# A change to a kernel

A Trainium2 kernel in raw Bass. Each change is traced through the code before it is run; then its result is given, and at the end why.

## The inputs

From the reference program:

~~~python
D_MODEL = 1024
BATCH = 1
SEQ = 512
DEPTH = 1
HEAD_DIM = 64
N_HEADS_NSA = 8
N_KV_NSA = 2
G_NSA = N_HEADS_NSA // N_KV_NSA
N_HEADS_SWA = 8
N_KV_SWA = 2
G_SWA = N_HEADS_SWA // N_KV_SWA
D_NSA = N_HEADS_NSA * HEAD_DIM
D_SWA = N_HEADS_SWA * HEAD_DIM
D_MIX = D_NSA + D_SWA
N_HEADS_TOTAL = N_HEADS_NSA + N_HEADS_SWA
KV_NSA = N_KV_NSA * HEAD_DIM
KV_SWA = N_KV_SWA * HEAD_DIM
N_NSA_BRANCHES = 3
IN_SPLITS = (D_NSA,) + (KV_NSA,) * (2 * N_NSA_BRANCHES) + (N_HEADS_NSA * N_NSA_BRANCHES, D_SWA, KV_SWA, KV_SWA)
N_IN = sum(IN_SPLITS)
CMP_LEN = 32
CMP_STRIDE = 16
CMP_HIDDEN = 256
SEL_LEN = 64
SEL_TOPK = 16
SEL_CHUNK = 64
NSA_WINDOW = 512
SWA_WINDOW = 128
BLOCK_Q = 128
N_EXPERTS = 16
N_GROUPS = 4
EXPERTS_PER_GROUP = N_EXPERTS // N_GROUPS
TOP_K = 2
D_EXPERT = 512
EPS = 1e-6
NEG_INF = -1e30
ATTN_SCALE = HEAD_DIM ** -0.5
kernel_name = 'hybrid_nsa_swa_sink_grouped_moe_adaln'
~~~

The reference program's inputs, by name, type and shape:

~~~text
x: float32 [1, 512, 1024]
c: float32 [1, 1024]
w_router: float32 [1024, 16]
ada_w: float32 [1, 1024, 6144]
ada_b: float32 [1, 6144]
norm1_g: float32 [1, 1024]
norm2_g: float32 [1, 1024]
w_in: float32 [1, 1024, 2072]
w_out: float32 [1, 1024, 1024]
nsa_q_gain: float32 [1, 64]
nsa_k_gain: float32 [1, 3, 64]
cmp_pos_k: float32 [1, 32, 64]
cmp_pos_v: float32 [1, 32, 64]
cmp_w1_k: float32 [1, 2048, 256]
cmp_w2_k: float32 [1, 256, 64]
cmp_w1_v: float32 [1, 2048, 256]
cmp_w2_v: float32 [1, 256, 64]
swa_q_gain: float32 [1, 64]
swa_k_gain: float32 [1, 64]
swa_sinks: float32 [1, 8]
beta_nsa: float32 [1, 512]
beta_swa: float32 [1, 512]
moe_w1: float32 [1, 16, 1024, 512]
moe_w3: float32 [1, 16, 1024, 512]
moe_w2: float32 [1, 16, 512, 1024]
~~~

## The kernel

This version passes the check below. Parts that the changes do not touch are left out, as marked.

~~~python
from contextlib import ExitStack
import concourse.bass as bass
from concourse import mybir
ALU = mybir.AluOpType
ACT = mybir.ActivationFunctionType
AX = mybir.AxisListType
F32 = mybir.dt.float32
BF16 = mybir.dt.bfloat16
I32 = mybir.dt.int32
U32 = mybir.dt.uint32
P = 128
T, D = 512, 1024
TT = T // P
KD = D // P
DH = 64
HN, HS, KV = 8, 8, 2
GQ = HN // KV
NK = 32
CMP_LEN, CMP_STRIDE, CMP_HID = 32, 16, 256
NC = (T - CMP_LEN) // CMP_STRIDE + 1
SWA_WINDOW = 128
NE, NG, EPG, DE = 16, 4, 4, 512
EPS = 1e-6
NEG = -1e30
ROUND = 2.0 ** 23
CHUNK = 4096
C_QN, C_KC, C_VC, C_KSL, C_VSL, C_KW, C_VW, C_GATE, C_QS, C_KS, C_VS = (
    0, 512, 640, 768, 896, 1024, 1152, 1280, 1304, 1816, 1944)
N_IN = 2072
W_GROUPS = [(0, 512), (512, 512), (1024, 280), (1304, 512), (1816, 256)]
R_QN, R_QS, R_KSL, R_KW, R_KS, N_R = 0, 8, 16, 18, 20, 22
NSA_UNITS = [[(3, 0, 0, 512, 0)], [(3, 1, 0, 512, 0)],
             [(0, 0, 0, 128, 0), (2, 0, 128, 384, 0)], [(0, 1, 0, 128, 0), (2, 1, 128, 384, 0)],
             [(1, 0, 0, 256, 0), (1, 1, 256, 256, 0)]]
SWA_UNITS = [[(0, 2, 0, 128, 0), (1, 2, 128, 256, 0)], [(2, 2, 0, 256, 128), (3, 2, 256, 256, 256)]]
NU, SU = len(NSA_UNITS), len(SWA_UNITS)
N_UNITS = GQ * (NU + SU)
SWA_SLOT = (0, 2, 3, 4)
BT = 32
NT = P // BT
HB, DN = DE // NT, D // NT
MIN_BLOCKS = 2
MAXB = (2 * T) // BT + MIN_BLOCKS * NE
N_ROWS = -(-(MAXB + 2) * BT // P) * P
def decoder_layer(nc, x, c, w_router, ada_w, ada_b, norm1_g, norm2_g, w_in, w_out, nsa_q_gain, nsa_k_gain,
# ... lines 46 to 48 left out
    slopes_nsa = [2.0 ** (-8.0 * (h + 1) / (HN + HS)) for h in range(HS, HN + HS)]
    ctx = ExitStack()
    with ctx:
        def sb(name, shape, dt=F32):
            return ctx.enter_context(nc.sbuf_tensor(name, shape, dt))
        def sem(name):
            return ctx.enter_context(nc.semaphore(name))
# ... lines 56 to 87 left out
        def view(at, *shape):
            n = 1
            for d in shape:
                n *= d
            v = att[:, at[0]:at[0] + n]
            at[0] += n
            if len(shape) == 2:
                v = v.rearrange("p (a b) -> p a b", a=shape[0])
            if len(shape) == 3:
                v = v.rearrange("p (a b c) -> p a b c", a=shape[0], b=shape[1])
            return v
        at = [0]
        probs = view(at, 3, 2, T)
        probsT = view(at, 2, 2, T)
        assert at[0] <= 5120
        khat = att[:, 0:3 * TT * P].rearrange("p (n i c) -> p n i c", n=3, i=TT)
# ... lines 104 to 129 left out
        nmax = sb("nmax", [P, 3, 2, 2])
        sums = sb("sums", [P, 3, 2, 2])
        fac = sb("fac", [P, 2, 2])
        esink = sb("esink", [P, 3, 2, 2])
        kcss = sb("kcss", [P, 4])
        cmp_w1 = ring[:, 0, 0:CMP_LEN * CMP_HID].rearrange("p (l n) -> p l n", l=CMP_LEN)
        cmp_w2 = ring[:, 0, 8192:8192 + 4 * DH].rearrange("p (a n) -> p a n", a=4)
        w_out_sb = ring[:, 0, 0:KD * D].rearrange("p (k n) -> p k n", k=KD)
        sqf = norm_x[:, :, :].rearrange("p i n -> p (i n)")
        gsm = att[:, 4096:4096 + (NE + 1) * NE].rearrange("p (e f) -> p e f", e=NE + 1)
        o_tmp = att[:, 3072:4096].rearrange("p (b n) -> p b n", b=2)
        junk2 = att[:, 4096:5120]
        at = [5120]
        aff, first, second, gate, cand, aff2 = [view(at, TT, NE) for _ in range(6)]
        top1, top2, gscore, gsel, gcand = [view(at, TT, NG) for _ in range(5)]
        orstd = view(at, 2 * TT)
        ssq2, rstd2, lmax, lsum, gmax, wsum = [view(at, TT) for _ in range(6)]
        descend = view(at, EPG)
        cmax4 = view(at, TT, NG)
        tri16 = view(at, NE + 1, NE)
        gsf = view(at, NE + 3)
        nb = view(at, NE)
        posf = view(at, 2 * TT)
        wab = view(at, 2 * TT)
        assert at[0] <= 6144
        mcount = sb("mcount", [P, TT * NE], BF16)
        tri_b = sb("tri_b", [P, P], BF16)
        ones_b = sb("ones_b", [P, P], BF16)
        zeros_f = sb("zeros_f", [P, 2 * P])
        idx = sb("idx", [P, 2 * TT], U32)
        block_start = sb("block_start", [1, NE + 3], I32)
        blkbuf = featT[:, :, :].rearrange("p k n -> p (k n)")
        xg = blkbuf[0:BT, 0:D]
        xgT = blkbuf[:, D:D + KD * BT].rearrange("p (k n) -> p k n", k=KD)
        silu = blkbuf[:, 2 * D:2 * D + HB]
        hmid = blkbuf[:, 2 * D + HB:2 * D + 2 * HB]
        hT = blkbuf[:, 2 * D + 2 * HB:2 * D + 2 * HB + P]
        y_sb = [blkbuf[:, 3 * D + n * DN:3 * D + (n + 1) * DN] for n in range(2)]
        y_last = [blkbuf[:, 3 * D + (2 + n) * DN:3 * D + (3 + n) * DN] for n in range(2)]
        yab = ring[:, :, 0:TT * D].rearrange("p b (i n) -> p b i n", i=TT)
        xs = nc.dram_tensor("expert_rows", (N_ROWS, D), F32, kind="Internal").ap()
        wr = sb("wr", [P, KD, NE])
        SLOT = (3, 0, 6)
        def chunk_of(slot, m, k):
            c = SLOT[slot] + m
            return pool_sb[:, c * CHUNK:(c + 1) * CHUNK].rearrange("p (k n) -> p k n", k=k)
        exp_w13 = [pool_sb[:, c * CHUNK:(c + 2) * CHUNK].rearrange("p (m k n) -> p m k n", m=2, k=KD) for c in SLOT]
        exp_w2 = [chunk_of(slot, 2, NT) for slot in range(3)]
        S2 = [ctx.enter_context(nc.psum_tensor(f"score{i}", [P, 2, 512], F32)) for i in range(2)]
        banks = [S2[0][:, 0, :], S2[0][:, 1, :], S2[1][:, 0, :], S2[1][:, 1, :]]
        banks += [ctx.enter_context(nc.psum_tensor(f"bank{i}", [P, 512], F32))[:, :] for i in range(4, 8)]
        s_small = sem("s_small")
        s_x = sem("s_x")
        s_ada_b = sem("s_ada_b")
        s_ada_b2 = sem("s_ada_b2")
        s_ada_w = [sem(f"s_ada_w{i}") for i in range(3)]
        s_win = [sem(f"s_win{i}") for i in range(3)]
        s_const = sem("s_const")
        s_acc0 = sem("s_acc0")
        s_small_t = sem("s_small_t")
        s_cols = sem("s_cols")
        s_ada_used = sem("s_ada_used")
        s_mod = sem("s_mod")
        s_modc = sem("s_modc")
        s_ssq = sem("s_ssq")
        s_nx = sem("s_nx")
        s_ms = sem("s_ms")
        s_rs = sem("s_rs")
        s_tr = sem("s_tr")
        s_u_a = sem("s_u_a")
        s_u_v = sem("s_u_v")
        s_sinks = sem("s_sinks")
        s_pad = sem("s_pad")
        n_o = sem("n_o")
        w_o = sem("w_o")
        s_pj = sem("s_pj")
        s_pje_a = sem("s_pje_a")
        s_pje_v = sem("s_pje_v")
        s_act = sem("s_act")
        s_dve = sem("s_dve")
        s_ce = sem("s_ce")
        s_out = sem("s_out")
        s_gp = sem("s_gp")
        s_sq = sem("s_sq")
        s_hred = sem("s_hred")
        s_hms = sem("s_hms")
        s_hrs = sem("s_hrs")
        s_hrs_q = sem("s_hrs_q")
        s_gexp = sem("s_gexp")
        s_khat = sem("s_khat")
        s_kt = sem("s_kt")
        s_kT = sem("s_kT")
        s_zt = sem("s_zt")
        s_zT = sem("s_zT")
        s_blk = sem("s_blk")
        s_hid = sem("s_hid")
        s_gelu = sem("s_gelu")
        s_hidt = sem("s_hidt")
        s_hidT = sem("s_hidT")
        s_kcv = sem("s_kcv")
        s_kcc = sem("s_kcc")
# ... lines 231 to 245 left out
        a_p = sem("a_p")
        a_d = sem("a_d")
        a_t = sem("a_t")
        a_ev_a = sem("a_ev_a")
        a_ev_v = sem("a_ev_v")
        a_pv = sem("a_pv")
        a_chain = sem("a_chain")
# ... lines 253 to 267 left out
        r_sq = sem("r_sq")
        r_ms = sem("r_ms")
        r_rs = sem("r_rs")
        r_xh = sem("r_xh")
        r_tr = sem("r_tr")
        r_ev_a = sem("r_ev_a")
        r_ev_v = sem("r_ev_v")
        r_lg = sem("r_lg")
        r_lm = sem("r_lm")
        r_ex = sem("r_ex")
        r_chain = sem("r_chain")
        e_w13 = [sem(f"e_w13_{b}") for b in range(3)]
        e_w2 = [sem(f"e_w2_{b}") for b in range(3)]
        o_fin = sem("o_fin")
        r_cnt = sem("r_cnt")
        r_rank = sem("r_rank")
        t_gs = sem("t_gs")
        t_idx = sem("t_idx")
        t_const = sem("t_const")
        t_zero = sem("t_zero")
        s_rows = sem("s_rows")
        s_ys = [sem(f"s_ys{n}") for n in range(2)]
        s_scat = sem("s_scat")
        s_xg = sem("s_xg")
        m_h1 = sem("m_h1")
        m_si = sem("m_si")
        m_h = sem("m_h")
        m_xt = sem("m_xt")
        m_xa = sem("m_xa")
        m_xv = sem("m_xv")
        m_ht = sem("m_ht")
        m_hT = sem("m_hT")
        m_y = sem("m_y")
        m_ye = sem("m_ye")
        c_g = [sem(f"c_g{i}") for i in range(TT)]
        out_t = out[0].rearrange("(i p) d -> p i d", p=P)
        x_t = x[0].rearrange("(i p) d -> p i d", p=P)
        ada_t = ada_w[0].rearrange("(k p) n -> k p n", p=P)
        win_t = w_in[0].rearrange("(k p) n -> p k n", p=P)
        KSRC = [(C_KSL, R_KSL, 2), (C_KW, R_KW, 3), (C_KS, R_KS, 5)]
        V_COL = {0: C_VSL, 1: C_VW, 2: C_VS}
        def unit_of(u):
            if u < GQ * NU:
                return u // NU, u % NU, NSA_UNITS[u % NU]
            i, j = (u - GQ * NU) // SU, (u - GQ * NU) % SU
            return GQ + i, j, SWA_UNITS[j]
        def slope_of(t, b):
            return slopes_nsa[b * GQ + t] if t < GQ else slopes_swa[b * GQ + t - GQ]
        def slot_of(t):
            return t % 2 if t < GQ else SWA_SLOT[t - GQ]
        def width(segs):
            return segs[-1][2] + segs[-1][3]
        def sq_heads(at0, nh):
            return sqf[:, at0:at0 + TT * nh * DH].rearrange("p (i h d) -> p i h d", i=TT, h=nh)
        block = ctx.enter_context(nc.Block())
        N_ZERO = N_ROWS // P
        def blocks_of(eng, e):
            lo = eng.value_load(block_start[0:1, bass.ds(e, 1)], min_val=0, max_val=MAXB - MIN_BLOCKS)
            hi = eng.value_load(block_start[0:1, bass.ds(e + 1, 1)], min_val=MIN_BLOCKS, max_val=MAXB)
            return lo, hi
        def all_blocks(eng):
            return eng.value_load(block_start[0:1, NE:NE + 1], min_val=MIN_BLOCKS * NE, max_val=MAXB)
        def block_pairs(eng):
            return eng.value_load(block_start[0:1, NE + 1:NE + 2], min_val=MIN_BLOCKS * NE // 2, max_val=MAXB // 2)
        N_SMALL = 16 * (9 + 12)
        @block.sync
        def _(sp):
            sp.dma_start(vrow[0:8, :], c.rearrange("a (r n) -> (a r) n", n=P)).then_inc(s_small, 16)
            sp.dma_start(x_sb[:], x_t).then_inc(s_x, 16)
            sp.dma_start(vrow[8:16, :], norm1_g.rearrange("a (r n) -> (a r) n", n=P)).then_inc(s_small, 16)
            sp.dma_start(vrow[16:24, :], norm2_g.rearrange("a (r n) -> (a r) n", n=P)).then_inc(s_small, 16)
            for b in range(2):
                half = slice(b * GQ * DH, (b + 1) * GQ * DH)
                sp.dma_start(vrow[24:28, b * DH:(b + 1) * DH], beta_nsa[0, half].rearrange("(i d) -> i d", d=DH)).then_inc(s_small, 16)
                sp.dma_start(vrow[28:32, b * DH:(b + 1) * DH], beta_swa[0, half].rearrange("(i d) -> i d", d=DH)).then_inc(s_small, 16)
            for n, pos in enumerate((cmp_pos_k, cmp_pos_v)):
                sp.dma_start(pos_row[:, n * P:(n + 1) * P], pos[0].rearrange("(l b) d -> l (b d)", b=2)).then_inc(s_small, 16)
            def load_ada(n):
                g, k = n // KD, n % KD
                if n >= 3:
                    sp.wait_ge(s_ada_used, n - 2)
                sp.dma_start(stage[:, n % 3, :], ada_t[k, :, g * 2048:(g + 1) * 2048]).then_inc(s_ada_w[n % 3], 16)
            for n in range(3):
                load_ada(n)
            for n in range(3, KD):
                load_ada(n)
            for g, (c0, w) in enumerate(W_GROUPS[:3]):
                if g == 1:
                    sp.wait_ge(s_win[0], 16)
                sp.dma_start(w_stage[:, g, :, 0:w], win_t[:, :, c0:c0 + w]).then_inc(s_win[g], 16)
            for n in range(KD, 3 * KD):
                load_ada(n)
            sp.wait_ge(s_pj, 5 * TT)
            for n, (w1, w2) in enumerate(((cmp_w1_k, cmp_w2_k), (cmp_w1_v, cmp_w2_v))):
                sp.dma_start(cmp_w1[:, n * CMP_LEN // 2:(n + 1) * CMP_LEN // 2, :], w1[0].rearrange("(l p) n -> p l n", p=P)).then_inc(s_cw, 16)
                sp.dma_start(cmp_w2[:, 2 * n:2 * n + 2, :], w2[0].rearrange("(b p) n -> p b n", p=P)).then_inc(s_cw, 16)
            sp.dma_start(wr[:], w_router.rearrange("(k p) n -> p k n", p=P)).then_inc(s_wr, 16)
            sp.wait_ge(t_zero, 1)
            for g in range(N_ZERO):
                sp.dma_start(xs[g * P:(g + 1) * P, :].rearrange("p (a n) -> p a n", n=2 * P),
                             zeros_f[:].unsqueeze(1).broadcast_to([P, D // (2 * P), 2 * P])).then_inc(s_rows, 16)
# ... lines 369 to 373 left out
            MOE_W = (moe_w1, moe_w3, moe_w2)
            def load_matrix(e, m):
                done = e_w2[e % 3] if m == 2 else e_w13[e % 3]
                sp.dma_start(chunk_of(e % 3, m, DE // P if m == 2 else KD),
                             MOE_W[m][0, e].rearrange("(k p) n -> p k n", p=P)).then_inc(done, 16)
            load_matrix(1, 2)
# ... lines 380 to 403 left out
        def _(act):
            def step(ins):
                step.n += 1
                ins.then_inc(s_act, 1)
                act.wait_ge(s_act, step.n)
# ... lines 409 to 427 left out
            for g, (c0, n) in enumerate(W_GROUPS):
                for i in range(1, TT, 2):
                    act.wait_ge(s_pj, g * TT + i + 1)
                    nc.scalar.activation(proj[:, i, c0:c0 + n], banks[4 + i][:, 0:n], ACT.Copy).then_inc(s_pje_a, 1)
                act.wait_ge(s_pje_v, 2 * (g + 1))
                act.wait_ge(s_pje_a, 2 * (g + 1))
# ... lines 434 to 443 left out
            for n in range(4):
                act.wait_ge(s_zt, n + 1)
                nc.scalar.activation(zT[0:DH, n, :], banks[2 + n][0:DH, :], ACT.Copy)
                nc.scalar.activation(zT[DH:P, n, 0:T - 1], banks[2 + n][DH:P, 1:T], ACT.Copy).then_inc(s_zT, 1)
            for n in range(3):
                act.wait_ge(s_kt, n + 1)
                nc.scalar.activation(kT[:, n, :], banks[n % 2], ACT.Copy,
                                     scale=gain_col[:, KSRC[n][2]:KSRC[n][2] + 1]).then_inc(s_kT, 1)
            act.wait_ge(s_hid, 1)
            for n in range(2):
                nc.scalar.activation(hid[0:KV * NC, n * CMP_HID:(n + 1) * CMP_HID], banks[4 + n][0:KV * NC, 0:CMP_HID],
                                     ACT.Gelu_apprx_tanh).then_inc(s_gelu, 1)
            act.wait_ge(s_hidt, 1)
            nc.scalar.activation(hidT[:], banks[6][:, 0:4 * KV * NC], ACT.Copy).then_inc(s_hidT, 1)
            act.wait_ge(s_kcc, 1)
            for v in range(KV):
                nc.scalar.activation(scr[0:NC, :], kc[0:NC, v, :], ACT.Square, accum_out=kcss[0:NC, v:v + 1]).then_inc(s_kcsq, 1)
                act.wait_ge(s_kcsq, v + 1)
            act.wait_ge(s_kct, 1)
            act.wait_ge(s_pad, 1)
            for b in range(2):
                half = slice(b * DH, (b + 1) * DH)
                m = nc.scalar.activation(kcBD[half, b * NK:b * NK + NC], banks[6][half, 0:NC], ACT.Copy, scale=gain_col[half, 1:2])
            m.then_inc(s_kcT, 1)
            def queries_T(t):
                act.wait_ge(a_qt, t + 1)
                gain = 0 if t < GQ else 4
                Y = banks[6 + (t if t < GQ else GQ) % 2]
                nc.scalar.activation(qT[:, slot_of(t), :], Y, ACT.Copy, scale=gain_col[:, gain:gain + 1]).then_inc(a_qT, 1)
            def out_T(t):
                last = NU * (t + 1) if t < GQ else GQ * NU + SU * (t - GQ + 1)
                act.wait_ge(a_pv, last)
                O = banks[6 + t % 2]
                nc.scalar.activation(squares[:, t, :], O, ACT.Square)
                nc.scalar.activation(featT[:, t, :], O, ACT.Copy, scale=vcol[:, 24 + t:25 + t]).then_inc(n_o if t < GQ else w_o, 1)
            def exps(u):
                t, j, segs = unit_of(u)
                act.wait_ge(a_m, u + 1)
                for b in range(2):
                    for n, (q, r, off, w, k0) in enumerate(segs):
                        p = probs[:, u % 3, b, off:off + w]
                        m = nc.scalar.activation(p, p, ACT.Exp, scale=-1.0, bias=nmax[:, u % 3, b, n:n + 1],
                                                 accum_out=sums[:, u % 3, b, n:n + 1])
                if t >= GQ:
                    m = nc.scalar.activation(esink[:, u % 3], esink[:, u % 3], ACT.Exp)
                m.then_inc(a_p, 1)
            def evac(u):
                t, j, segs = unit_of(u)
                act.wait_ge(a_t, u + 1)
                if u >= 2:
                    act.wait_ge(a_pv, u - 1)
                nc.scalar.activation(probsT[:, u % 2, 0, 0:width(segs)], banks[4][:, 0:width(segs)], ACT.Copy).then_inc(a_ev_a, 1)
            def cmp_exp(t):
                act.wait_ge(c_m, t + 1)
                for b in range(2):
                    m = nc.scalar.activation(scm[:, :, b, :], scm[:, :, b, :], ACT.Exp, scale=slope_of(t, b))
                m.then_inc(c_e, 1)
            def cmp_T(t):
                act.wait_ge(c_t, t + 1)
                nc.scalar.activation(pcT[0:2 * NK, :], banks[6 + t % 2][0:2 * NK, :], ACT.Copy).then_inc(c_T, 1)
            queries_T(0)
            exps(0)
            cmp_exp(0)
            exps(1)
            cmp_T(0)
            for u in range(N_UNITS):
                t, j, segs = unit_of(u)
                evac(u)
                if t < GQ - 1 and j == 1:
                    queries_T(t + 1)
                if t == GQ - 1 and j >= 1:
                    queries_T(GQ + j - 1)
                if j == 0 and t > 0:
                    out_T(t - 1)
                    if t < GQ:
                        cmp_T(t)
                if u + 2 < N_UNITS:
                    exps(u + 2)
                if t < GQ - 1 and j == 3:
                    cmp_exp(t + 1)
            out_T(2 * GQ - 1)
            act.wait_ge(o_rs, 1)
            def scaled(j):
                act.wait_ge(o_pj, j + 1)
                if j >= 2:
                    act.wait_ge(o_x, j - 1)
                nc.scalar.activation(o_tmp[:, j % 2, :], banks[2 * (j % 2)], ACT.Copy, scale=orstd[:, j // 2:j // 2 + 1]).then_inc(o_a, 1)
            def squares2(i):
                act.wait_ge(o_x, 2 * i + 2)
                nc.scalar.activation(junk2, x_sb[:, i, :], ACT.Square, accum_out=ssq2[:, i:i + 1]).then_inc(r_sq, 1)
                act.wait_ge(r_sq, i + 1)
            def u2_out(i):
                act.wait_ge(r_tr, i + 1)
                for k in range(4):
                    m = nc.scalar.activation(featT[:, 4 + k, i * P:(i + 1) * P], banks[5 + 2 * (i % 2)][:, k * P:(k + 1) * P],
                                             ACT.Identity, scale=mod_col[:, 20 + k:21 + k], bias=mod_col[:, 28 + k:29 + k])
                m.then_inc(r_ev_a, 1)
            for j in range(2 * TT):
                scaled(j)
                if j % 2 == 1 and j >= 3:
                    squares2((j - 3) // 2)
                if j % 2 == 1 and j >= 5:
                    u2_out((j - 5) // 2)
            squares2(3)
# ... lines 548 to 551 left out
            def xg_load(g):
                act.dma_start(xg, xs[bass.ds(g * BT, BT), :]).then_inc(s_xg, 16)
            def xg_T(g):
                for k in range(3):
                    m = nc.scalar.activation(xgT[:, 5 + k, :], banks[5][:, k * BT:(k + 1) * BT], ACT.Identity,
                                             scale=mod_col[:, 21 + k:22 + k], bias=mod_col[:, 29 + k:30 + k])
                m.then_inc(m_xa, 1)
            def block_of_rows(g):
                act.wait_ge(m_h1, g + 1)
                nc.scalar.activation(silu, banks[0][:, 0:HB], ACT.Silu).then_inc(m_si, 1)
                act.wait_ge(m_xt, g + 2)
                xg_load(g + 2)
                xg_T(g + 1)
                act.wait_ge(m_ht, g + 1)
                nc.scalar.activation(hT, banks[6][:, 0:P], ACT.Copy).then_inc(m_hT, 1)
            act.wait_ge(s_scat, 16 * 2 * TT)
            xg_load(0)
# ... lines 569 to 575 left out
            act.wait_ge(s_xg, total * 16 + 32)
            nc.scalar.activation(ssq2, ssq2, ACT.Copy)
        @block.gpsimd
        def _(pool):
# ... lines 580 to 648 left out
            def store_rows(y, g, n):
                pool.wait_ge(m_ye, g + 2)
                pool.dma_start(xs[bass.ds(g * BT, BT), :].rearrange("r (h n) -> h r n", h=NT), y).then_inc(s_ys[n], 16)
# ... lines 652 to 665 left out
        def _(dve):
            def step(ins):
                step.n += 1
                ins.then_inc(s_dve, 1)
                dve.wait_ge(s_dve, step.n)
# ... lines 671 to 679 left out
            def ada(n):
                g, k = n // KD, n % KD
                dve.wait_ge(s_ada_w[n % 3], 16 * (n // 3 + 1))
                if k == 0:
                    if g < 2:
                        dve.wait_ge(s_ada_b, 32)
                    else:
                        dve.wait_ge(s_ada_b2, 16)
                if n > 0:
                    dve.wait_ge(s_ada_used, n)
                nc.vector.scalar_tensor_tensor(out=acc[:, g % 2, :], in0=stage[:, n % 3, :], scalar=cond[:, k:k + 1],
                                               in1=acc[:, g % 2, :], op0=ALU.mult, op1=ALU.add).then_inc(s_ada_used, 1)
# ... lines 692 to 710 left out
            for g, (c0, w) in enumerate(W_GROUPS):
                for i in range(0, TT, 2):
                    dve.wait_ge(s_pj, g * TT + i + 1)
                    nc.vector.tensor_copy(proj[:, i, c0:c0 + w], banks[4 + i][:, 0:w]).then_inc(s_pje_v, 1)
                    if i == 0 and g > 0:
                        dve.wait_ge(s_sq, g)
                        at0, r0, nh = [(0, R_QN, 8), (0, R_KSL, 2), (512, R_KW, 2), (2048, R_QS, 8)][g - 1]
# ... lines 718 to 769 left out
            nc.vector.tensor_scalar(kcss[0:NC, 0:2], kcss[0:NC, 0:2], 1.0 / DH, EPS, ALU.mult, ALU.add).then_inc(s_kcms, 1)
            dve.wait_ge(s_kcrs, 1)
            dve.wait_ge(s_kcc, 1)
            for v in range(KV):
                ins = nc.vector.tensor_scalar(kchat[0:NC, v * DH:(v + 1) * DH], kc[0:NC, v, :], kcss[0:NC, v:v + 1], None, ALU.mult)
            ins.then_inc(s_kchat, 1)
            def chain(ins, sem, base):
                chain.n += 1
                ins.then_inc(sem, 1)
                dve.wait_ge(sem, base + chain.n)
            chain.n = 0
            def ac(ins):
                chain(ins, a_chain, 0)
            dve.wait_ge(s_mask, 1)
            dve.wait_ge(s_hrs_q, 1)
            ac(nc.vector.tensor_tensor(hrstd[:, :, 0:HN + HS], hrstd[:, :, 0:HN + HS],
                                       qscale[:].unsqueeze(1).broadcast_to([P, TT, HN + HS]), ALU.mult))
            dve.wait_ge(s_sinks, 16)
            ac(nc.vector.tensor_scalar(neg_sinks[:], sinks[:], -1.0, None, ALU.mult))
            def queries(t):
                c0, r0 = (C_QN, R_QN) if t < GQ else (C_QS, R_QS)
                g = t % GQ
                if t >= 2:
                    dve.wait_ge(a_qt, t - 1)
                q = proj[:, :, c0:c0 + HN * DH].rearrange("p i (b g d) -> p i b g d", b=2, g=GQ)[:, :, :, g, :]
                rs = hrstd[:, :, r0:r0 + HN].rearrange("p i (b g) -> p i b g", b=2)[:, :, :, g]
                nc.vector.tensor_tensor(qhat[t % 2].rearrange("p i (b d) -> p i b d", b=2), q,
                                        rs.unsqueeze(3).broadcast_to([P, TT, 2, DH]), ALU.mult).then_inc(a_q, 1)
            def masked(u):
                t, j, segs = unit_of(u)
                dve.wait_ge(a_s, u + 1)
                if u >= 3:
                    dve.wait_ge(a_t, u - 2)
                for b in range(2):
                    for n, (q, r, off, w, k0) in enumerate(segs):
                        lay = strip[:, 512 - w:512] if t < GQ else strip_w[:, 256 - w:256]
                        least = 3.0e38 if t < GQ else neg_sinks[:, b * GQ + t - GQ:b * GQ + t - GQ + 1]
                        m = nc.vector.tensor_tensor_reduce(out=probs[:, u % 3, b, off:off + w], in0=banks[2 * (u % 2) + b][:, off:off + w], in1=lay,
                                                           scale=-slope_of(t, b), scalar=least, op0=ALU.add, op1=ALU.min,
                                                           accum_out=nmax[:, u % 3, b, n:n + 1])
                if t >= GQ:
                    ac(m)
                    sk = sinks[:].rearrange("p (b g) -> p b g", b=2)[:, :, t - GQ:t - GQ + 1].broadcast_to([P, 2, 2])
                    m = nc.vector.tensor_tensor(esink[:, u % 3], nmax[:, u % 3], sk, ALU.add)
                m.then_inc(a_m, 1)
            gates5 = gates[:].rearrange("p (a z) (b g c) -> p a z b g c", z=2, b=2, g=GQ)
            def weights(u):
                t, j, segs = unit_of(u)
                ns = len(segs)
                dve.wait_ge(a_p, u + 1)
                f = fac[:, :, 0:ns]
                if t >= GQ:
                    ac(nc.vector.tensor_tensor(f, sums[:, u % 3], esink[:, u % 3], ALU.add))
                    ac(nc.vector.reciprocal(f, f))
                else:
                    ac(nc.vector.reciprocal(f, sums[:, u % 3, :, 0:ns]))
                    if j < 2:
                        g = gates5[:, 1, 1, :, t, 1 + j].unsqueeze(2)
                    elif j < 4:
                        g = gates5[:, :, 0, :, t, j - 1].rearrange("p a b -> p b a")
                    else:
                        g = gates5[:, 0, 1, :, t, 1:3]
                    ac(nc.vector.tensor_tensor(f, f, g, ALU.mult))
                for b in range(2):
                    for n in range(ns):
                        q, r, off, w, k0 = segs[n]
                        p = probs[:, u % 3, b, off:off + w]
                        m = nc.vector.tensor_scalar(p, p, fac[:, b, n:n + 1], None, ALU.mult)
                m.then_inc(a_d, 1)
            def evac(u):
                t, j, segs = unit_of(u)
                dve.wait_ge(a_t, u + 1)
                if u >= 2:
                    dve.wait_ge(a_pv, u - 1)
                nc.vector.tensor_copy(probsT[:, u % 2, 1, 0:width(segs)], banks[5][:, 0:width(segs)]).then_inc(a_ev_v, 1)
            def cmp_masked(t):
                dve.wait_ge(c_s, t + 1)
                if t > 0:
                    dve.wait_ge(c_t, t)
                Y = banks[6 + t % 2][:, 0:TT * 2 * NK].rearrange("p (i b n) -> p i b n", i=TT, b=2)
                ac(nc.vector.tensor_tensor(scm, Y, strip_c.unsqueeze(2).broadcast_to([P, TT, 2, NK]), ALU.add))
                ac(nc.vector.tensor_reduce(cmax[:], scm, AX.X, ALU.max, negate=True))
                nc.vector.tensor_tensor(scm, scm, cmax[:].unsqueeze(3).broadcast_to([P, TT, 2, NK]), ALU.add).then_inc(c_m, 1)
            def cmp_weights(t):
                dve.wait_ge(c_e, t + 1)
                ac(nc.vector.tensor_reduce(cfac[:], scm, AX.X, ALU.add))
                ac(nc.vector.reciprocal(cfac[:], cfac[:]))
                g = gates[:].rearrange("p i (b g c) -> p i b g c", b=2, g=GQ)[:, :, :, t, 0]
                ac(nc.vector.tensor_tensor(cfac[:], cfac[:], g, ALU.mult))
                nc.vector.tensor_tensor(scm, scm, cfac[:].unsqueeze(3).broadcast_to([P, TT, 2, NK]), ALU.mult).then_inc(c_w, 1)
            def add_squares(n):
                if n < GQ:
                    dve.wait_ge(n_o, n + 1)
                else:
                    dve.wait_ge(w_o, n - GQ + 1)
                first = n // GQ * GQ
                add_squares.n += 1
                nc.vector.tensor_tensor(squares[:, first, :], squares[:, first, :], squares[:, n, :], ALU.add).then_inc(o_sq, 1)
                dve.wait_ge(o_sq, add_squares.n)
            add_squares.n = 0
            queries(0)
            masked(0)
            cmp_masked(0)
            masked(1)
            weights(0)
            cmp_weights(0)
            for u in range(N_UNITS):
                t, j, segs = unit_of(u)
                if u + 2 < N_UNITS:
                    masked(u + 2)
                evac(u)
                if u + 1 < N_UNITS:
                    weights(u + 1)
                if t < GQ - 1 and j == 0:
                    queries(t + 1)
                if t == GQ - 1 and j < GQ:
                    queries(GQ + j)
                if t < GQ - 1 and j == 3:
                    cmp_masked(t + 1)
                if t < GQ - 1 and j == 4:
                    cmp_weights(t + 1)
                if 0 < t < GQ and j == 2 and t > 1:
                    add_squares(t - 1)
                if t == GQ and j == 1:
                    add_squares(GQ - 1)
                if t > GQ + 1 and j == 1:
                    add_squares(t - 1)
            add_squares(2 * GQ - 1)
# ... lines 898 to 901 left out
            def residual1(j):
                i, h = j // 2, slice((j % 2) * 512, (j % 2 + 1) * 512)
                dve.wait_ge(o_a, j + 1)
                t = o_tmp[:, j % 2, :]
                chain(nc.vector.scalar_tensor_tensor(out=t, in0=banks[2 * (j % 2) + 1], scalar=orstd[:, TT + i:TT + i + 1], in1=t,
                                                     op0=ALU.mult, op1=ALU.add), r_chain, 0)
                chain(nc.vector.tensor_tensor(t, t, gate1_row[:, h], ALU.mult), r_chain, 0)
                nc.vector.tensor_tensor(x_sb[:, i, h], x_sb[:, i, h], t, ALU.add).then_inc(o_x, 1)
            def norm2(i):
                dve.wait_ge(r_sq, i + 1)
                nc.vector.tensor_scalar(rstd2[:, i:i + 1], ssq2[:, i:i + 1], 1.0 / D, EPS, ALU.mult, ALU.add).then_inc(r_ms, 1)
                dve.wait_ge(r_rs, i + 1)
                dve.wait_ge(o_x, 2 * i + 2)
                nc.vector.tensor_scalar(norm_x[:, i, :], x_sb[:, i, :], rstd2[:, i:i + 1], None, ALU.mult).then_inc(r_xh, 1)
            def u2_out(i):
                dve.wait_ge(r_tr, i + 1)
                for k in range(4):
                    m = nc.vector.tensor_scalar(featT[:, k, i * P:(i + 1) * P], banks[4 + 2 * (i % 2)][:, k * P:(k + 1) * P],
                                                mod_col[:, 16 + k:17 + k], mod_col[:, 24 + k:25 + k], ALU.mult, ALU.add)
                m.then_inc(r_ev_v, 1)
            for j in range(2 * TT):
                residual1(j)
                if j % 2 == 1 and j >= 3:
                    norm2((j - 3) // 2)
                if j % 2 == 1 and j >= 5:
                    u2_out((j - 5) // 2)
            norm2(3)
            u2_out(2)
            u2_out(3)
            def ch(ins):
                chain(ins, r_chain, 0)
            def g4(v):
                return v.rearrange("p i (g e) -> p (i g) e", e=EPG)
            def flat(v):
                return v.rearrange("p i g -> p (i g)")
            def over(v, n):
                return v.unsqueeze(2).broadcast_to([P, v.shape[1], n])
            dve.wait_ge(r_lg, TT)
            dve.wait_ge(s_desc, 1)
# ... lines 941 to 947 left out
            def first_max(onehot, scores, best, work, count):
                ch(nc.vector.tensor_reduce(best, scores, AX.X, ALU.max))
                ch(nc.vector.tensor_tensor(work, scores, over(best, EPG), ALU.is_equal))
                ch(nc.vector.tensor_tensor(work, work, descend.unsqueeze(1).broadcast_to([P, count, EPG]), ALU.mult))
                ch(nc.vector.tensor_reduce(flat(cmax4)[:, 0:count], work, AX.X, ALU.max))
                ch(nc.vector.tensor_tensor(onehot, work, over(flat(cmax4)[:, 0:count], EPG), ALU.is_equal))
# ... lines 954 to 989 left out
            def xg_T(g):
                dve.wait_ge(m_xt, g + 1)
                for k in range(5):
                    m = nc.vector.tensor_scalar(xgT[:, k, :], banks[4][:, k * BT:(k + 1) * BT], mod_col[:, 16 + k:17 + k],
                                                mod_col[:, 24 + k:25 + k], ALU.mult, ALU.add)
                m.then_inc(m_xv, 1)
            def rows_out(y, upto):
                dve.wait_ge(m_y, upto)
                nc.vector.tensor_tensor(y, banks[2][:, 0:DN], gate2_part[:], ALU.mult).then_inc(m_ye, 1)
            def block_of_rows(g):
                dve.wait_ge(m_si, g + 1)
                nc.vector.tensor_tensor(hmid, silu, banks[0][:, HB:2 * HB], ALU.mult).then_inc(m_h, 1)
                xg_T(g + 1)
# ... lines 1003 to 1028 left out
        def _(pe):
# ... lines 1030 to 1039 left out
            def x_transposes(k):
                if k == KD - 1:
                    pe.wait_ge(s_u_v, 1)
                for i in range(TT):
                    m = nc.tensor.transpose(banks[k % 7][:, i * P:(i + 1) * P], norm_x[:, i, k * P:(k + 1) * P], ident[:])
                m.then_inc(s_tr, 1)
# ... lines 1046 to 1054 left out
            def project(g, i):
                c0, n = W_GROUPS[g]
                if i == 0:
                    pe.wait_ge(s_win[g % 3], 16 * (g // 3 + 1))
                if g > 0:
                    pe.wait_ge(s_pje_v if i % 2 == 0 else s_pje_a, 2 * (g - 1) + i // 2 + 1)
                elif i == 3:
                    pe.wait_ge(s_modc, 1)
                for k in range(KD):
                    m = nc.tensor.matmul(banks[4 + i][:, 0:n], featT[:, k, i * P:(i + 1) * P], w_stage[:, g % 3, k, 0:n],
                                         start=(k == 0), stop=(k == KD - 1))
                m.then_inc(s_pj, 1)
            for g in range(len(W_GROUPS)):
                for i in range(TT):
                    project(g, i)
                if g in (2, 4):
                    b = 1 if g == 2 else 0
                    pe.wait_ge(s_ada_used, 16 if g == 2 else 24)
                    if g == 4:
                        pe.wait_ge(s_modc, 2)
                    row, col = (0, 1024) if g == 2 else (1024, 0)
                    for h in range(2):
                        nc.tensor.matmul(banks[h][:], ones[:], acc[:, b, row + h * 512:row + (h + 1) * 512], start=True, stop=True)
# ... lines 1078 to 1098 left out
            pe.wait_ge(s_cw, 64)
            for s2 in range(2):
                for l in range(CMP_LEN // 2):
                    m = nc.tensor.matmul(banks[4 + s2][0:KV * NC, 0:CMP_HID], blk[:, s2 * CMP_LEN // 2 + l, :],
                                         cmp_w1[:, s2 * CMP_LEN // 2 + l, :], start=(l == 0), stop=(l == CMP_LEN // 2 - 1))
            m.then_inc(s_hid, 1)
            pe.wait_ge(s_gelu, 2)
            for n in range(4):
                m = nc.tensor.transpose(banks[6][:, n * KV * NC:(n + 1) * KV * NC], hid[0:KV * NC, n * P:(n + 1) * P],
                                        ident[0:KV * NC, 0:KV * NC])
            m.then_inc(s_hidt, 1)
            pe.wait_ge(s_hidT, 1)
            for s2 in range(2):
                for v in range(KV):
                    for hb in range(2):
                        o = (2 * s2 + hb) * KV * NC + v * NC
                        p0 = s2 * v * NK
                        m = nc.tensor.matmul(banks[7][p0:p0 + NC, (2 * s2 + v) * DH:(2 * s2 + v + 1) * DH], hidT[:, o:o + NC],
                                             cmp_w2[:, 2 * s2 + hb, :], start=(hb == 0), stop=(hb == 1))
            m.then_inc(s_kcv, 1)
            pe.wait_ge(s_kchat, 1)
            nc.tensor.transpose(banks[6][:, 0:NC], kchat[0:NC, :], ident[0:NC, 0:NC]).then_inc(s_kct, 1)
            pe.wait_ge(s_kcT, 1)
            def queries_T(t):
                pe.wait_ge(a_q, t + 1)
                Y = banks[6 + (t if t < GQ else GQ) % 2]
                if t > GQ:
                    pe.wait_ge(a_qT, t)
                if GQ >= t >= 2:
                    pe.wait_ge(n_o, t - 1)
                for i in range(TT):
                    m = nc.tensor.transpose(Y[:, i * P:(i + 1) * P], qhat[t % 2][:, i, :], ident[:])
                m.then_inc(a_qt, 1)
            def scores(u):
                t, j, segs = unit_of(u)
                if j == 0:
                    pe.wait_ge(a_qT, t + 1)
                if u >= 2:
                    pe.wait_ge(a_m, u - 1)
                for q, r, off, w, k0 in segs:
                    for b in range(2):
                        half = slice(b * DH, (b + 1) * DH)
                        m = nc.tensor.matmul(banks[2 * (u % 2) + b][:, off:off + w], qT[half, slot_of(t), q * P:(q + 1) * P],
                                             kT[half, r, k0:k0 + w], start=True, stop=True)
                m.then_inc(a_s, 1)
            def weighed_T(u):
                t, j, segs = unit_of(u)
                pe.wait_ge(a_d, u + 1)
                if u >= 1:
                    pe.wait_ge(a_ev_a, u)
                    pe.wait_ge(a_ev_v, u)
                for q, r, off, w, k0 in segs:
                    for at0 in range(off, off + w, P):
                        for b in range(2):
                            m = nc.tensor.transpose(banks[4 + b][:, at0:at0 + P], probs[:, u % 3, b, at0:at0 + P], ident[:])
                m.then_inc(a_t, 1)
            def values(u):
                t, j, segs = unit_of(u)
                O = banks[6 + t % 2]
                if j == 0:
                    if t >= 2:
                        pe.wait_ge(n_o, min(t - 1, GQ))
                    if t > GQ + 1:
                        pe.wait_ge(w_o, t - GQ - 1)
                    if t < GQ:
                        pe.wait_ge(c_T, t + 1)
                        nc.tensor.matmul(O, vcBD[0:2 * NK, :], pcT[0:2 * NK, :], start=True, stop=False, skip_group_check=True)
                    else:
                        if t == GQ:
                            pe.wait_ge(a_qT, 2 * GQ)
                        nc.tensor.matmul(O, zeros_b[:, 0:P], zeros_b[:], start=True, stop=False, skip_group_check=True)
                pe.wait_ge(a_ev_a, u + 1)
                pe.wait_ge(a_ev_v, u + 1)
                for q, r, off, w, k0 in segs:
                    for n in range(w // P):
                        for b in range(2):
                            m = nc.tensor.matmul(O[b * DH:(b + 1) * DH, q * P:(q + 1) * P],
                                                 proj[:, k0 // P + n, V_COL[r] + b * DH:V_COL[r] + (b + 1) * DH],
                                                 probsT[:, u % 2, b, off + n * P:off + (n + 1) * P], start=False, stop=False,
                                                 skip_group_check=True)
                m.then_inc(a_pv, 1)
            def cmp_scores(t):
                pe.wait_ge(a_qT, t + 1)
                for i in range(TT):
                    m = nc.tensor.matmul(banks[6 + t % 2][:, i * 2 * NK:(i + 1) * 2 * NK], qT[:, slot_of(t), i * P:(i + 1) * P], kcBD,
                                         start=True, stop=True)
                m.then_inc(c_s, 1)
            def cmp_T(t):
                pe.wait_ge(c_w, t + 1)
                for i in range(TT):
                    m = nc.tensor.matmul(banks[6 + t % 2][0:2 * NK, i * P:(i + 1) * P], scm[:, i, :, :].rearrange("p b n -> p (b n)"),
                                         ident[:], start=True, stop=True)
                m.then_inc(c_t, 1)
            queries_T(0)
            pe.wait_ge(s_kT, 3)
            scores(0)
            cmp_scores(0)
            scores(1)
            scores(2)
            cmp_T(0)
            for u in range(N_UNITS):
                t, j, segs = unit_of(u)
                weighed_T(u)
                if u >= 1:
                    values(u - 1)
                if t < GQ - 1 and j == 1:
                    queries_T(t + 1)
                if t == GQ - 1 and j >= 1:
                    queries_T(GQ + j - 1)
                if t < GQ - 1 and j == 2:
                    cmp_scores(t + 1)
                if t < GQ - 1 and j == 4:
                    cmp_T(t + 1)
                if u + 3 < N_UNITS:
                    scores(u + 3)
            values(N_UNITS - 1)
            pe.wait_ge(s_wo, 64)
            pe.wait_ge(a_m, N_UNITS)
            pe.wait_ge(n_o, GQ)
            def half_project(j, g):
                i, h = j // 2, slice((j % 2) * 512, (j % 2 + 1) * 512)
                for k in range(4):
                    m = nc.tensor.matmul(banks[2 * (j % 2) + g], featT[:, 4 * g + k, i * P:(i + 1) * P], w_out_sb[:, 4 * g + k, h],
                                         start=(k == 0), stop=(k == 3))
                return m
            def out_project(j):
                pe.wait_ge(o_x, j - 1)
                half_project(j, 0)
                half_project(j, 1).then_inc(o_pj, 1)
# ... lines 1228 to 1239 left out
            def x_hat_T(i):
                pe.wait_ge(r_xh, i + 1)
                if i == 1:
                    pe.wait_ge(o_ms, 1)
                if i >= 2:
                    pe.wait_ge(r_ev_a, i - 1)
                    pe.wait_ge(r_ev_v, i - 1)
                for k in range(KD):
                    m = nc.tensor.transpose(banks[4 + 2 * (i % 2) + k // 4][:, (k % 4) * P:(k % 4 + 1) * P], norm_x[:, i, k * P:(k + 1) * P],
                                            ident[:])
                m.then_inc(r_tr, 1)
            def logits(i):
                pe.wait_ge(r_ev_a, i + 1)
                pe.wait_ge(r_ev_v, i + 1)
                for k in range(KD):
                    m = nc.tensor.matmul(banks[0][:, i * NE:(i + 1) * NE], featT[:, k, i * P:(i + 1) * P], wr[:, k, :],
                                         start=(k == 0), stop=(k == KD - 1))
                m.then_inc(r_lg, 1)
            for j in range(2, 2 * TT):
                out_project(j)
                if j % 2 == 1 and j >= 5:
                    x_hat_T((j - 5) // 2)
            pe.wait_ge(s_wr, 16)
# ... lines 1263 to 1269 left out
            for i in range(TT + 1):
                o = slice(i * NE, (i + 1) * NE)
                for j in range(i):
                    m = nc.tensor.matmul(banks[1][:, o], ones_b[:], mcount[:, j * NE:(j + 1) * NE], start=(j == 0),
                                         stop=(i == TT and j == TT - 1))
                if i < TT:
                    m = nc.tensor.matmul(banks[1][:, o], tri_b[:], mcount[:, o], start=(i == 0), stop=True)
            m.then_inc(r_rank, 1)
            def xg_T():
                for k in range(KD):
                    at0 = (k % 5) * BT
                    m = nc.tensor.transpose(banks[4 + k // 5][:, at0:at0 + BT], xg[:, k * P:(k + 1) * P], ident[0:BT, 0:BT])
                m.then_inc(m_xt, 1)
            def inner(slot, g):
                pe.wait_ge(m_xa, g + 1)
                pe.wait_ge(m_xv, g + 1)
                for k in range(KD):
                    if k == KD - 1:
                        pe.wait_ge(s_xg, g * 16 + 32)
                    for h in range(NT):
                        mm = nc.tensor.matmul(banks[0][h * BT:(h + 1) * BT, 0:2 * HB], xgT[:, k, :], exp_w13[slot][:, :, k, h * HB:(h + 1) * HB],
                                              start=(k == 0), stop=(k == KD - 1))
                mm.then_inc(m_h1, 1)
            def outer(g, slot):
                pe.wait_ge(m_hT, g + 1)
                pe.wait_ge(m_ye, g + 1)
                for c in range(NT):
                    for h in range(NT):
                        mm = nc.tensor.matmul(banks[2][h * BT:(h + 1) * BT, 0:DN], hT[:, c * BT:(c + 1) * BT],
                                              exp_w2[slot][:, c, h * DN:(h + 1) * DN], start=(c == 0), stop=(c == NT - 1))
                mm.then_inc(m_y, 1)
            def inner_T(g):
                pe.wait_ge(m_h, g + 1)
                nc.tensor.transpose(banks[6][:, 0:P], hmid, ident[:]).then_inc(m_ht, 1)
            def stage_of(g, slot, slot_before, uses):
                pe.wait_ge(e_w13[slot], uses * 32)
                inner(slot, g)
                xg_T()
                pe.wait_ge(e_w2[slot], uses * 16)
                outer(g - 1, slot_before)
                inner_T(g)
            def expert(e, slot, uses):
                lo, hi = blocks_of(pe, e)
                stage_of(lo, slot, (slot + 2) % 3, uses)
                with pe.Fori(lo + 1, hi) as g:
                    stage_of(g, slot, slot, uses)
# ... lines 1316 to 1328 left out
_INS = ['x', 'c', 'w_router', 'ada_w', 'ada_b', 'norm1_g', 'norm2_g', 'w_in', 'w_out', 'nsa_q_gain', 'nsa_k_gain',
        'cmp_pos_k', 'cmp_pos_v', 'cmp_w1_k', 'cmp_w2_k', 'cmp_w1_v', 'cmp_w2_v', 'swa_q_gain', 'swa_k_gain',
        'swa_sinks', 'beta_nsa', 'beta_swa', 'moe_w1', 'moe_w3', 'moe_w2']
def kernel(**inputs):
# ... lines 1333 to 1338 left out
    for name in _INS:
        a = _np.ascontiguousarray(inputs[name])
        arrays[f"in_{name}"] = a
        args.append(nc.dram_tensor(f"in_{name}", a.shape, _mybir.dt.from_np(a.dtype), kind="ExternalInput").ap())
    args.append(nc.dram_tensor("out_dram", (1, T, D), F32, kind="ExternalOutput").ap())
    decoder_layer(nc, *args)
    r = _run(nc, [arrays], core_ids=[0])
    return r.results[0]["out_dram"]
~~~

## The check

Each version is built for the chip and then run in the instruction-level simulator with its race detector on. The run must end, and the outputs must be finite and agree with the reference within bounds. A version can fail by a data race, a semaphore race, a deadlock, NaN or inf, wrong values, a read of memory that it has not written, or a refusal by the build. The simulator fills memory that was never written with NaN and refuses most reads of bytes that still belong to an earlier tile.

## Change 1, to the kernel above

~~~diff
--- before.py
+++ after.py
@@ -177,7 +177,9 @@
         exp_w2 = [chunk_of(slot, 2, NT) for slot in range(3)]
         S2 = [ctx.enter_context(nc.psum_tensor(f"score{i}", [P, 2, 512], F32)) for i in range(2)]
         banks = [S2[0][:, 0, :], S2[0][:, 1, :], S2[1][:, 0, :], S2[1][:, 1, :]]
-        banks += [ctx.enter_context(nc.psum_tensor(f"bank{i}", [P, 512], F32))[:, :] for i in range(4, 8)]
+        T2 = ctx.enter_context(nc.psum_tensor("bank4", [P, 2, 512], F32))
+        banks += [T2[:, 0, :], T2[:, 1, :]]
+        banks += [ctx.enter_context(nc.psum_tensor(f"bank{i}", [P, 512], F32))[:, :] for i in range(6, 8)]
         s_small = sem("s_small")
         s_x = sem("s_x")
         s_ada_b = sem("s_ada_b")
@@ -315,6 +317,10 @@
             return slopes_nsa[b * GQ + t] if t < GQ else slopes_swa[b * GQ + t - GQ]
         def slot_of(t):
             return t % 2 if t < GQ else SWA_SLOT[t - GQ]
+        def one_copy(u):
+            return u < GQ * NU and u % NU < 2
+        def dve_copies(n):
+            return sum(not one_copy(u) for u in range(n))
         def width(segs):
             return segs[-1][2] + segs[-1][3]
         def sq_heads(at0, nh):
@@ -492,7 +498,10 @@
                 act.wait_ge(a_t, u + 1)
                 if u >= 2:
                     act.wait_ge(a_pv, u - 1)
-                nc.scalar.activation(probsT[:, u % 2, 0, 0:width(segs)], banks[4][:, 0:width(segs)], ACT.Copy).then_inc(a_ev_a, 1)
+                if one_copy(u):
+                    nc.scalar.activation(probsT[:, u % 2, :, :], T2[:, :, :], ACT.Copy).then_inc(a_ev_a, 1)
+                else:
+                    nc.scalar.activation(probsT[:, u % 2, 0, 0:width(segs)], banks[4][:, 0:width(segs)], ACT.Copy).then_inc(a_ev_a, 1)
             def cmp_exp(t):
                 act.wait_ge(c_m, t + 1)
                 for b in range(2):
@@ -817,6 +826,8 @@
                 t, j, segs = unit_of(u)
                 ns = len(segs)
                 dve.wait_ge(a_p, u + 1)
+                if u >= 1:
+                    dve.wait_ge(a_d, u)
                 f = fac[:, :, 0:ns]
                 if t >= GQ:
                     ac(nc.vector.tensor_tensor(f, sums[:, u % 3], esink[:, u % 3], ALU.add))
@@ -837,6 +848,8 @@
                         m = nc.vector.tensor_scalar(p, p, fac[:, b, n:n + 1], None, ALU.mult)
                 m.then_inc(a_d, 1)
             def evac(u):
+                if one_copy(u):
+                    return
                 t, j, segs = unit_of(u)
                 dve.wait_ge(a_t, u + 1)
                 if u >= 2:
@@ -1146,7 +1159,8 @@
                 pe.wait_ge(a_d, u + 1)
                 if u >= 1:
                     pe.wait_ge(a_ev_a, u)
-                    pe.wait_ge(a_ev_v, u)
+                    if dve_copies(u):
+                        pe.wait_ge(a_ev_v, dve_copies(u))
                 for q, r, off, w, k0 in segs:
                     for at0 in range(off, off + w, P):
                         for b in range(2):
@@ -1168,7 +1182,8 @@
                             pe.wait_ge(a_qT, 2 * GQ)
                         nc.tensor.matmul(O, zeros_b[:, 0:P], zeros_b[:], start=True, stop=False, skip_group_check=True)
                 pe.wait_ge(a_ev_a, u + 1)
-                pe.wait_ge(a_ev_v, u + 1)
+                if dve_copies(u + 1):
+                    pe.wait_ge(a_ev_v, dve_copies(u + 1))
                 for q, r, off, w, k0 in segs:
                     for n in range(w // P):
                         for b in range(2):
~~~

### Trace

1. The hunks in order.
   - H1: the PSUM tensors `bank4` and `bank5` become one tensor `T2` of `[P, 2, 512]` F32. `banks[4]` and `banks[5]` become its two halves.
   - H2: adds the helpers `one_copy(u)` and `dve_copies(n)`.
   - H3: ACT `evac` copies all of `T2` into `probsT[:, u % 2, :, :]` for one-copy units and still increments `a_ev_a` once.
   - H4: DVE `weights(u)` gains a wait of `a_d` for `u`.
   - H5: DVE `evac` returns early for one-copy units, with no `a_t` or `a_pv` wait, no write of half 1 and no `a_ev_v`.
   - H6: PE `weighed_T` waits `a_ev_v` for `dve_copies(u)`, and skips the wait at zero.
   - H7: PE `values` waits `a_ev_v` for `dve_copies(u + 1)`, and skips it at zero.

2. H1, space. PSUM holds 8 banks of 2 KiB per partition. `score0` and `score1` take two each, `T2` takes 2 × 512 × 4 = 4096 bytes, which is two, and `bank6` and `bank7` take one each. The total is 8. In the printed declaration order `T2` covers banks 4 and 5, aligned as the score tensors are. Each half `T2[:, 0, :]` is a `[P, 512]` view, so `banks[4 + i][:, 0:n]` and `banks[5][:, k * BT:(k + 1) * BT]` keep their meaning. No matmul output crosses a half: the widest is 512 columns.

3. H3, is the operand legal? Input `T2[:, :, :]` is `[P, 2, 512]` in PSUM, fp32. Output is `probsT[:, u % 2, :, :]`, where `probsT = view(at, 2, 2, T)` gives `[P, 2, 512]`, so the shapes agree. The Trainium skill's advanced-details page says a single trn2 instruction may read several PSUM banks, and 1024 elements is below ScalarE's stated 4K free size for PSUM. The output is SBUF.

4. H2, which units? `NU` = 5, `SU` = 2, `GQ` = 4, so `N_UNITS` = 28. `one_copy` holds for u = 0, 1, 5, 6, 10, 11, 15, 16. Their segments are `(3, 0, 0, 512, 0)` and `(3, 1, 0, 512, 0)`, both of width 512. `weighed_T` writes at0 = 0, 128, 256, 384 for b = 0 and 1, so every column of both banks is fresh before the whole-tensor copy. Nothing unwritten is read.

5. H6, does PE overwrite bank 5 too soon? Before `weighed_T(1)`, unit 0 was read by ACT: `a_ev_a` ≥ 1 covers both banks, and `dve_copies(1)` = 0 skips the other wait. Before `weighed_T(2)`: `a_ev_a` ≥ 2, none on DVE. Before `weighed_T(3)`: `a_ev_a` ≥ 3, and `dve_copies(3)` = 1, the copy of unit 2. Before `weighed_T(5)`: `a_ev_v` ≥ 3, units 2, 3 and 4. Before `weighed_T(7)`: `a_ev_a` ≥ 7 covers units 5 and 6, `a_ev_v` ≥ 3. Before `weighed_T(27)`: `dve_copies(27)` = 27 − 8 = 19. Each count equals the DVE copies of units below u, and DVE issues them in order, so each wait names one increment.

6. Can ACT and DVE read bank 5 at once, a collision? The change of reader falls at u = 5. ACT's read waits `a_t` ≥ 6. PE reaches that increment only after `a_ev_v` ≥ 3, so DVE's read of unit 4 has completed. In the other direction, at u = 2, DVE waits `a_t` ≥ 3, and `weighed_T(2)` waited `a_ev_a` ≥ 2, past ACT's read of unit 1. Every reader change passes through PE.

7. H7, does `values` see both halves? `values(0)`: `a_ev_a` ≥ 1, from the single ACT copy of both halves. `values(2)`: `a_ev_a` ≥ 3 and `dve_copies(3)` = 1. `values(6)`: `a_ev_a` ≥ 7, with `a_ev_v` ≥ 3 already old. `values(27)`: `dve_copies(28)` = 20, the total that DVE produces. All are reachable.

8. Reuse of `probsT`. At u = 2 DVE writes slot 0 half 1, last written by ACT at u = 0. It waits `a_pv` ≥ 1, and `values(0)` waited on ACT's copy. At u = 5 ACT writes slot 1, whose half 1 DVE wrote at u = 3. ACT waits `a_pv` ≥ 4, and `values(3)` waited `a_ev_v` ≥ `dve_copies(4)` = 2, which includes unit 3. Both the write-after-write and the write-after-read are ordered through PE. The earlier occupants of those `att` columns are partly left out: kernel. For the first ACT write, `a_t` ≥ 1 follows `a_d` ≥ 1, which follows all earlier DVE work on its in-order queue.

9. H5 removes DVE's `a_t` wait at eight units, and its `a_pv` wait at those of them with u ≥ 2. What leaned on them? The first candidate is `fac`: `weights(1)` writes it with `reciprocal`, while the scaling of `weights(0)` reads it. Formerly `evac(0)` waited `a_t` ≥ 1, which follows `a_d` ≥ 1. H4 now supplies `dve.wait_ge(a_d, u)` ahead of the first write of `f`, so `weights(1)` waits for 1. The awaited increment is on the last `tensor_scalar` of the preceding `weights`, earlier in the same queue, so it cannot block for ever. It is the u-th increment of a semaphore that only DVE raises.

10. Do `probs`, `nmax`, `sums` and `esink` lean on them? `masked(3)`, run in trip u = 1, writes `probs[0]` and waits `a_t` ≥ 1 itself. Its `nmax[0]` was last read by `exps(0)`, and `weights(0)` waited `a_p` ≥ 1. `exps(3)` rewrites `sums[0]` after `a_m` ≥ 4, which DVE raises after `weights(0)` has read it. `esink` is touched only at t ≥ 4, where no unit is one-copy.

11. Do the other DVE functions lean on them? `queries(1)` in trip 0 writes `qhat[1]`. DVE has just passed `masked(2)`, which waits `a_s` ≥ 3, so PE has done everything through `scores(2)`. The lost knowledge is only `cmp_T(0)` and `weighed_T(0)`, which read `scm`, `probs` and `ident`. `queries(2)` in trip 5 waits `a_qt` ≥ 1, and `queries(4)` and `queries(5)` in trips 15 and 16 wait 3 and 4. `cmp_masked` and `cmp_weights` run at j = 3 and 4, after a kept `evac`, and have their own `c_s`, `c_t`, `c_e`. `add_squares` waits `n_o` or `w_o`. The storage of `qhat` is left out: kernel; the printed lines show no overlap.

12. Could it deadlock? Trip 0: DVE `masked(2)` needs `scores(2)`, which PE issues before the loop; `weights(1)` needs `exps(1)`, issued by ACT before its loop, and `a_d` ≥ 1. PE `weighed_T(0)` needs `a_d` ≥ 1, already given. ACT `evac(0)` needs `a_t` ≥ 1. PE `weighed_T(1)` needs `a_ev_a` ≥ 1 and `a_d` ≥ 2. A middle trip u = 6: ACT `evac(6)` needs `a_t` ≥ 7 and `a_pv` ≥ 5; PE runs `values(4)` in trip 5, before `weighed_T(6)`. DVE waits on less than before. No printed line waits for an `a_ev_v` total of 28; lines 1228 to 1239 are left out: kernel.

13. After the attention phase, `evac(27)` is a kept DVE copy, and `x_hat_T` writes banks 4 and 5 only after `o_x` and `r_xh`, long past those reads. The riskiest new access is ACT's read of bank 5 and its write of `probsT` half 1. It is closed by `pe.wait_ge(a_ev_a, u)` with `pe.wait_ge(a_ev_v, dve_copies(u))` on one side, and by `act.wait_ge(a_pv, u - 1)` on the other. The lost ordering on `fac` is restored by the `a_d` wait. No fault is found in the printed lines, so the forecast is that the version passes; the remaining doubt is the left-out aliases and waits.

Verdict before the run: it passes the check (chance of passing: 90 in 100).

### Result

The version passed the check. It also gave the right result on a Trainium2 chip.

## Why change 1 passed

A near version failed with a data race:

~~~text
RaceCondition: Single-core race (core 0)
WRITE(fac) without proper synchronization with prior op READ(fac) which is DVE instruction #118, but this WRITE is only synchronized with DVE instructions through #117.
Prior Instruction I-1262 : DVE TensorScalarPtr wait:S[a_chain]>=11 out=[dt.float32@pool_sb_set+33792:[[38912, 128], [1, 512]]] in=[dt.float32@pool_sb_set+33792:[[38912, 128], [1, 512]], dt.float32@fac_set:[[4, 128], [1, 1]]] op0=AluOpType.mult reverse0=False op1=AluOpType.bypass reverse1=False apply_transpose=False is_tensor_scalar_addr=False is_scalar_tensor_tensor=False is_tensor_tensor_scan=False negate_second_output=False 
[cut]
~~~

From that version to this one:

~~~diff
--- before.py
+++ after.py
@@ -827,4 +827,6 @@
                 ns = len(segs)
                 dve.wait_ge(a_p, u + 1)
+                if u >= 1:
+                    dve.wait_ge(a_d, u)
                 f = fac[:, :, 0:ns]
                 if t >= GQ:
~~~

The change could most easily have broken at `fac`, which every `weights(u)` rewrites. In the kernel before the change, DVE's `evac(u)` waited `a_t` ≥ u + 1 ahead of `weights(u + 1)`. PE raises `a_t` only after `pe.wait_ge(a_d, u + 1)`, so that wait also told DVE that the scaling in `weights(u)` had finished reading `fac`. Change 1 returns early from DVE's `evac` for one-copy units, and that wait goes with it.

The line that keeps it right is `dve.wait_ge(a_d, u)` under `if u >= 1`, ahead of the first write of `f`. The increment it awaits is on the last `tensor_scalar` of the previous `weights`.

The near version differs by exactly these two lines. Its message names a WRITE of `fac` against a prior READ by DVE instruction #118, synchronized only through #117. The printed reader is the `TensorScalarPtr` multiply with `fac_set` as scalar, which is `nc.vector.tensor_scalar(p, p, fac[:, b, n:n + 1], None, ALU.mult)`.

The rule comes from the message: program order on DVE does not count as ordering that write after that read. The VectorE page measures only same-engine read-after-write as unsafe without a semaphore; it does not measure this write-after-read.

The trace in hindsight. The forecast was right. Step 9 decided it: it named `fac`, the lost `a_t` wait and the `a_d` wait that replaces it, as the near version's message confirms. Its example pair is misplaced, though: between `weights(0)` and `weights(1)` the `ac` waits of `cmp_weights(0)`, on later DVE work, still order the rewrite. The message's reader waits `a_chain` ≥ 11, which is the scaling in `weights(1)`, so the unordered rewrite is the `reciprocal` of `weights(2)`, after the skipped `evac(1)`. Recounted: one-copy units 0, 1, 5, 6, 10, 11, 15, 16; `dve_copies` of 3, 4, 5, 27 and 28 gives 1, 2, 3, 19 and 20. Steps 8, 11 and 12 touched left-out lines: the earlier occupants of the `att` columns, the storage of `qhat`, and possible later waits on `a_ev_v`. The passing run settles those doubts for the checker, and the chip run gave the right result.

To carry over. When a change drops an engine's cross-engine wait, list the buffers that engine rewrites afterwards and check that each still has a semaphore wait or an explicit drain ordering the rewrite after its last read, its own engine's reads included.
